# A change to a kernel

A Trainium2 kernel in raw Bass. Each change is traced through the code before it is run; then its result is given, and at the end why.

## The inputs

From the reference program:

~~~python
D_MODEL = 1024
BATCH = 1
SEQ = 256
DEPTH = 4
HEAD_DIM = 64
N_HEADS = D_MODEL // HEAD_DIM
D_FF = 2816
NORM_EPS = 1e-6
N_MIXERS = 3
REL_BUCKETS = 32
REL_MAX_DIST = 1024
QBLK = 128
A_KV_HEADS = 2
A_WINDOW = 128
B_KV_GROUPS = 4
CMP_LEN = 32
CMP_STRIDE = 16
CMP_HIDDEN = 256
SLC_BLK = 64
SLC_TOPK = 16
B_WINDOW = 512
B_QCHUNK = 128
MOBA_BLK = 256
MOBA_TOPK = 3
MOBA_QCHUNK = 64
NEG = -1e30
TINY = 1e-30
A_IN = N_HEADS * HEAD_DIM + 2 * A_KV_HEADS * HEAD_DIM
B_IN = N_HEADS * HEAD_DIM + 6 * B_KV_GROUPS * HEAD_DIM + 3 * N_HEADS
C_IN = 3 * N_HEADS * HEAD_DIM
N_A_LAYERS = (DEPTH + 2) // 3
N_B_LAYERS = (DEPTH + 1) // 3
N_C_LAYERS = DEPTH // 3
DEPTH_2 = 1
GRID_W = 64
N_Q_HEADS = 8
N_KV_HEADS = 2
GQA_GROUP = N_Q_HEADS // N_KV_HEADS
ATTN_W = N_Q_HEADS * HEAD_DIM
KV_W = N_KV_HEADS * HEAD_DIM
Q_BLOCK = 128
ROPE_THETA = 10000.0
SSD_HEAD_DIM = 64
SSD_HEADS = 8
SSD_W = SSD_HEADS * SSD_HEAD_DIM
SSD_GROUPS = 2
HEADS_PER_GROUP = SSD_HEADS // SSD_GROUPS
def setup_inputs(seed=0):
    out = dict(first_inputs(seed))
    for name, value in second_inputs(seed + 1).items():
        if name != "x":
            out[name + "_2"] = value
    return out
def setup_inputs(seed=0):
    import zlib
    import numpy as np
    out = dict(_drawn_inputs(seed))
    spreads = {}
    factors = {'norm_mix_w_2': 8.0,
     'b_gate_2': 8.0,
     'q_norm_w_2': 8.0,
     'k_norm_w_2': 8.0,
     'conv_b_2': 8.0,
     'dt_bias_2': 3.019,
     'd_skip_2': 81.421,
     'ssd_norm_w_2': 8.0,
     'norm_ffn_w_2': 7.272,
     'b_router_group_2': 8.0,
     'b_router_expert_2': 33.271}
    for name, (base, spread) in spreads.items():
        noise = np.random.default_rng([zlib.crc32(name.encode()), seed]).standard_normal(out[name].shape)
        drawn = base * np.exp(spread * noise) if base else spread * noise
        out[name] = __import__('jax').numpy.asarray(drawn.astype(out[name].dtype))
    for name, factor in factors.items():
        out[name] = (out[name] * factor).astype(out[name].dtype)
    return out
~~~

## The kernel

This version passes the check below. Parts that the changes do not touch are left out, as marked.

~~~python
from contextlib import ExitStack
import numpy as np
import concourse.bass as bass
from concourse import mybir
F32 = mybir.dt.float32
F32R = mybir.dt.float32r
I32 = mybir.dt.int32
ALU = mybir.AluOpType
ACT = mybir.ActivationFunctionType
AX = mybir.AxisListType.X
P = 128
SEQ = 256
# ... lines 13 to 53 left out
SLOTS = 5 * P
# ... lines 55 to 110 left out
    slots, units = [], []
# ... lines 112 to 116 left out
        for T in tiles:
# ... lines 118 to 196 left out
class Program:
# ... lines 198 to 209 left out
    def map_memory(self):
# ... lines 211 to 264 left out
        self.zc = mix("cmp_tokens", [P, 2, G_B, SEQ])
# ... lines 266 to 400 left out
                for _ in range(b["pairs"]):
                    self.fills.append(("split", split))
                    split += 1
                fill += b["pairs"]
                tile += b["tiles"]
                if kind == "moe":
                    b["slots"], b["units"] = expert_units()
                    b["items_before"] = item
            else:
                b["m"] = mixers
                mixers += 1
                b["attn"] = Attn(kind)
                b["loads"], b["items"] = self.mixer_layout(b)
                for q, it in enumerate(b["items"]):
                    it["by"] = "dve" if it["form"] == "T" else "act"
                    ev[it["by"]] += 1
                    it["ev"] = ev[it["by"]]
                for f, load in enumerate(b["loads"]):
                    last = max((q for q, it in enumerate(b["items"]) if it["fill"] == f), default=None)
                    if load[0] == "rows" and f != b["wo_fill"] + 1:
                        self.fills.append(("used", used))
                        used += 1
                    elif load[0] == "rows":
                        self.fills.append(("y", n))
                    else:
                        self.fills.append(("proj", item + last + 1))
                fill += len(b["loads"])
                item += len(b["items"])
                b["units"] = units_of(b)
                b["sunit0"], b["out0"] = sunit, outs
                unit += len(b["units"])
                sunit += sum(u["si"] is not None for u in b["units"])
                outs += len(b["units"])
                b["outs"] = outs
        self.gain_rows = []
        for b in self.blocks:
            g, kind = ins["norm_g"], b["kind"]
            if kind == "ffn":
                o = 4 * b["sub"]
                self.gain_rows.append(g[b["layer"], o, :])
                b["post_gain"] = g[b["layer"], o + 1:o + 2, :]
            elif kind in ("A", "B", "C"):
                self.gain_rows.append(g[b["layer"], 2, :])
                b["post_gain"] = g[b["layer"], 3:4, :]
            elif kind == "H":
                self.gain_rows.append(ins["norm_mix_w_2"][0, :])
            else:
                self.gain_rows.append(ins["norm_ffn_w_2"][0, :])
    def mixer_layout(self, b):
        ins, kind = self.ins, b["kind"]
        loads, items = [], []
        def cols(w, *ranges):
            loads.append(("cols", w, ranges))
            return len(loads) - 1
        def T(f, c0, dst, **kw):
            items.append(dict(form="T", fill=f, c0=c0, dst=dst, **kw))
        def N(f, c0, n, dsts, **kw):
            for a in range(NT):
                items.append(dict(form="N", fill=f, a=a, c0=c0, n=n, dst=dsts[a], **kw))
        def Q(f, r):
            T(f, 128 * (r % 4), self.qT[:, r, :])
        if kind == "A":
            w = ins["a_w_in"][b["j"]]
            kv = cols(w, (1024, 256))
            qs = [cols(w, (512 * c, 512)) for c in range(2)]
            T(kv, 0, None, both=0)
            Q(qs[0], 0)
            N(kv, 128, 128, [self.v[:, a, 0:128] for a in range(NT)])
            for r in range(1, 8):
                Q(qs[r // 4], r)
            b["ahead"] = 6
            b["steps"] = [[6], [7], [8], [9], [10]]
            b["zc_last"] = len(items)
            b["need_qk"] = [4, 6, 8, 10]
            b["need_v"] = [[2, 3]] * 4
            b["wo_step"] = 6
            wo = ins["a_w_out"][b["j"]]
        elif kind == "B":
            w = ins["b_w_in"][0]
            win = cols(w, (2048, 560))
# ... lines 481 to 512 stand in the diff
            w = ins["c_w_in"][0]
            vs, qs, ks = [], [], []
            vs.append(cols(w, (2 * D, 512)))
            for c in range(2):
                qs.append(cols(w, (512 * c, 512)))
                ks.append(cols(w, (D + 512 * c, 512)))
            vs.append(cols(w, (2 * D + 512, 512)))
            def K(r):
                T(ks[r // 4], 128 * (r % 4), self.kT[:, r, :])
            def V(c, a):
                items.append(dict(form="N", fill=vs[c], a=a, c0=0, n=512, dst=self.v[:, a, 512 * c:512 * c + 512]))
            Q(qs[0], 0), K(0), V(0, 0), V(0, 1), Q(qs[0], 1), K(1), Q(qs[0], 2)
            K(2), Q(qs[0], 3), K(3), Q(qs[1], 4), K(4), Q(qs[1], 5), K(5), V(1, 0)
            Q(qs[1], 6), K(6), Q(qs[1], 7), K(7), V(1, 1)
            b["ahead"] = 7
            b["zc_last"] = len(items)
            b["steps"] = [[7, 8], [9, 10], [11, 12], [13, 14], [15, 16], [17, 18], [19]]
            b["need_qk"] = [5, 9, 13, 18]
            b["need_v"] = [[2, 3]] * 2 + [[14, 19]] * 2
            b["wo_step"] = 7
            wo = ins["c_w_out"][0]
        else:
            w = ins["w_in_2"][0]
            c0 = H_QK + 128 + SSD_W
            f = cols(w, (c0, 4 * P))
            for t in range(4):
                T(f, t * P, None)
            f = cols(w, (c0 + 4 * P, 2 * P + 2 * SSD_H))
            for t in range(2):
                T(f, t * P, None)
            N(f, 2 * P, 2 * SSD_H, [self.dt[:, a, :] for a in range(NT)])
            f = cols(w, (H_QK, 128 + SSD_W))
            N(f, 128, SSD_W, [self.z[:, a, :] for a in range(NT)], silu=True)
            N(f, 0, 128, [self.v[:, a, 0:128] for a in range(NT)])
            f = cols(w, (0, H_QK))
            N(f, 0, H_Q, [self.qk[:, a, 0:H_Q] for a in range(NT)])
            N(f, H_Q, 128, [self.qk[:, a, H_Q:] for a in range(NT)])
            c0 += CONV_T * P + 2 * SSD_H
            for g in range(4):
                f = cols(w, (c0 + 512 * g, 512))
                N(f, 0, 512, [self.gates[:, a, 512 * g:512 * g + 512] for a in range(NT)], row=512 * g)
            b["ao_fill"] = len(loads)
            loads.append(("rows", ins["w_attn_o_2"][0], 0, 4))
            b["so_fill"] = len(loads)
            loads.append(("rows", ins["w_ssd_o_2"][0], 0, 4))
            wo = ins["w_out_2"][0]
        b["wo_fill"] = len(loads)
        for c in range(2):
            loads.append(("rows", wo, 4 * c, 4))
        return loads, items
    def link(self, engine, name, ins):
        self.chain[name] += 1
        sem = self.sem.chain_dve if name == "dve" else self.sem.chain_act
        ins.then_inc(sem, 1)
        engine.wait_ge(sem, self.chain[name])
    def plink(self, pool, ins):
        self.chain["pool"] += 1
        ins.then_inc(self.sem.mean_sq, 1)
        pool.wait_ge(self.sem.mean_sq, self.chain["pool"])
    def fill_of(self, b, f):
        n = b["fill0"] + f
        return n % RING, 16 * (n + 1)
def stream_weights(K, sp):
    ins = K.ins
    def wait_free(n):
        if n >= RING:
            how, k = K.fills[n - RING]
            if how == "split":
                sp.wait_ge(K.sem.dn_lo, 2 * (k + 1))
            elif how == "proj":
                sp.wait_ge(K.sem.proj, k)
            elif how == "y":
                sp.wait_ge(K.sem.y_done, 4 * (k + 1))
            else:
                sp.wait_ge(K.sem.slots_used, k + 1)
    def wait_landed(j, n):
        if n >= 1:
            sp.wait_ge(K.sem_raw[j], 16 * n)
    def slot_view(slot):
        return K.raw[:, slot, :]
# ... lines 593 to 670 left out
def mixer_parts(K, load, slot):
    cuts = [(0, 3), (3, 6), (6, 8)]
    if load[0] == "cols":
# ... lines 674 to 685 left out
def store_x(K, sp):
    out = K.out[0].rearrange("(a p) d -> p a d", p=P)
    for h, a in x_order(None):
        cols = slice(h * 512, (h + 1) * 512)
        sp.wait_ge(K.sem.x_right if h else K.sem.x_left, 2 * (len(K.blocks) - 1) + a + 1)
        sp.dma_start(out[:, a, cols], K.x[:, a, cols]).then_inc(K.sem.out_done, 16)
# ... lines 692 to 770 left out
def dve_add_left(K, dve, b, a, first):
    cols = slice(0, P) if first else slice(P, 512)
    x = K.x[:, a, cols]
    dve.wait_ge(K.sem.y_scaled, 4 * b["p"] + 2 * a + 1)
    dve.wait_ge(K.sem.r_post, NT * b["p"] + a + 1)
    K.nc.vector.scalar_tensor_tensor(out=x, in0=K.xs[:, a, cols], scalar=K.st[:, POST_R + a:POST_R + a + 1],
# ... lines 777 to 798 left out
    else:
        dve_gain_y(K, dve, prev, 0, 0)
        dve_gain_y(K, dve, prev, 1, 0)
        dve_add_left(K, dve, prev, 0, True)
        dve_add_left(K, dve, prev, 0, False)
        dve_add_right(K, dve, prev, 0)
        dve_gain_y(K, dve, prev, 0, 1)
        dve_gain_y(K, dve, prev, 1, 1)
        dve_add_left(K, dve, prev, 1, True)
        dve_add_left(K, dve, prev, 1, False)
def dve_update(K, dve, prev, b):
    if has_post(prev):
        dve_update_most(K, dve, prev)
        for a in range(0 if prev["kind"] == "ffn" else 1, NT):
            dve_add_right(K, dve, prev, a)
    else:
        for h, a in x_order(b):
            dve_add_plain(K, dve, prev, h, a)
def dve_low_h(K, dve, b, k):
    g = K.gcol[:, b["t"] * KT + k:b["t"] * KT + k + 1]
    dve.wait_ge(K.sem.hk_hi, KT * b["t"] + k + 1)
    K.nc.vector.scalar_tensor_tensor(out=K.hT_lo[:, k, :], in0=turned_k(K, k), scalar=g,
                                     in1=K.hT_hi[:, k, :].bitcast(F32), op0=ALU.mult, op1=ALU.subtract)\
        .then_inc(K.sem.hk_lo, 1)
def dve_into_folded(K, dve, prev, b):
    if prev is None:
        dve_lo_gu(K, dve, 0, b["fill0"] % RING, b["tile0"] + 1)
        for k in range(4):
            dve_low_h(K, dve, b, k)
        dve_start_rest(K, dve)
        for k in range(4, KT):
            dve_low_h(K, dve, b, k)
        dve_lo_gu(K, dve, 1, b["fill0"] % RING, b["tile0"] + 2)
    else:
        dve_update_most(K, dve, prev)
        dve_low_h(K, dve, b, 0)
        dve_low_h(K, dve, b, 1)
        if prev["kind"] == "ffn":
            dve_add_right(K, dve, prev, 0)
            dve_low_h(K, dve, b, 2)
        dve_add_right(K, dve, prev, 1)
        for k in range(3 if prev["kind"] == "ffn" else 2, KT):
            dve_low_h(K, dve, b, k)
    dve_lo_dn(K, dve, 0, b["fill0"] % RING, b["tile0"] + 1)
def act_into_turned(K, act, prev, b):
    f, T0, F0 = b["t"], b["tile0"], b["fill0"]
    def high(k):
        g = K.gcol[:, f * KT + k:f * KT + k + 1]
        act.wait_ge(K.sem.x_tr, KT * f + k + 1)
        K.nc.scalar.activation(K.hT_hi[:, k, :] if folds(b) else K.hT[:, k, :], turned_k(K, k), ACT.Copy, scale=g)\
            .then_inc(K.sem.hk_hi, 1)
    if prev is None:
        act.wait_ge(K.sem.raw_first, 32)
        K.nc.scalar.activation(K.gu_hi[:, 0, :, :], raw_gu(K, F0 % RING, 0), ACT.Copy).then_inc(K.sem.gu_hi, 1)
        act.wait_ge(K.sem.gcol, 1)
        for k in range(4):
            high(k)
        act_split_gu(K, act, 1, F0 % RING, 16 * (F0 + 1))
        for k in range(4, KT):
            high(k)
        for h, a in x_order(b):
            act_x_square(K, act, b, h, a)
        act_split_dn(K, act, 0, F0 % RING, 16 * (F0 + 1), None)
    else:
        if folds(b):
            act_split_dn(K, act, 0, F0 % RING, 16 * (F0 + 1), T0 - 1 if folds(prev) else None)
        for k in range(4):
            high(k)
        act_x_square(K, act, b, 0, 0)
        act_x_square(K, act, b, 0, 1)
        act_x_square(K, act, b, 1, 0)
        high(4)
        high(5)
        act_x_square(K, act, b, 1, 1)
        high(6)
        high(7)
    act.wait_ge(K.sem.r2_ps, f + 1)
    K.nc.scalar.activation(K.r2_bc[:, :], K.psum[:, 4, 0:SEQ], ACT.Copy).then_inc(K.sem.r2_bc, 1)
def turned_k(K, k):
    return K.psum[:, (4, 5, 6, 7, 1, 3, 4, 5)[k], (k // 4) * SEQ:(k // 4 + 1) * SEQ]
# ... lines 879 to 884 stand in the diff
def pe_turn_x(K, pe, b, h):
    if b["n"] == 0:
        pe.wait_ge(K.sem.consts_in, 16)
    if h == 1 and b["n"]:
        wait_x(K, pe, b, 1, 1)
    if h == 1 and not b["n"]:
        pe.wait_ge(K.sem.gcol, 2)
        if K.uses_bias:
            pe.wait_ge(K.sem.bias_sum, 1)
    for k0, k1 in ((0, 1), (1, 4)) if h == 0 and b["n"] else ((4 * h, 4 * h + 4),):
        for a in range(NT):
            if k0 == 0 and k1 == 1:
                pe.wait_ge(K.sem.x_first, 2 * (b["p"] - 1) + a + 1)
            else:
                wait_x(K, pe, b, h, a)
            for k in range(k0, k1):
                ins = K.nc.tensor.transpose(turned_k(K, k)[:, a * P:(a + 1) * P], K.x[:, a, k * P:(k + 1) * P], K.ident)
                if a == 1:
                    ins.then_inc(K.sem.x_tr, 1)
    if h == 0 and not b["n"]:
        pe_start_rest(K, pe)
def pe_rstd_rows(K, pe, b):
    pe.wait_ge(K.sem.r_pre, NT * (b["n"] + 1))
    for a in range(NT):
        ins = K.nc.tensor.matmul(K.psum[:, 4, a * P:(a + 1) * P],
                                 K.st[:, PRE_R + a:PRE_R + a + 1].to_broadcast([P, P]), K.ident,
                                 start=True, stop=True)
    ins.then_inc(K.sem.r2_ps, 1)
def pool_gains(K, pool, b):
    n = b["n"]
    nc = K.nc
    if has_post(b):
        if n:
            pool.wait_ge(K.sem.x_left, 2 * n)
            pool.wait_ge(K.sem.x_right, 2 * n)
        else:
            pool.wait_ge(K.sem.gcol, 1)
        nc.gpsimd.dma_start(K.gain[1][:, :], b["post_gain"].to_broadcast([P, D])).then_inc(K.sem.gain1, 16)
def raw_gu(K, slot, t):
    r = K.raw[:, slot, :] if isinstance(slot, int) else K.raw[:, bass.ds(slot, 1), :].rearrange("p a s -> p (a s)")
    return r[:, 0:2 * KT * PAIR].rearrange("p (k f) -> p k f", f=PAIR)[:, :, t * P:(t + 1) * P]
def raw_dn(K, slot, t):
    r = K.raw[:, slot, :] if isinstance(slot, int) else K.raw[:, bass.ds(slot, 1), :].rearrange("p a s -> p (a s)")
    o = 2 * KT * PAIR + t * D
    return r[:, o:o + D]
def act_split_gu(K, act, t, slot, landed):
    act.wait_ge(K.sem_raw[0], landed)
    act.wait_ge(K.sem_raw[1], landed)
    K.nc.scalar.activation(K.gu_hi[:, t, :, :], raw_gu(K, slot, t), ACT.Copy).then_inc(K.sem.gu_hi, 1)
def act_split_dn(K, act, t, slot, landed, dn_free):
    act.wait_ge(K.sem_raw[2], landed)
    if dn_free is not None:
        act.wait_ge(K.sem.down_done, dn_free)
    K.nc.scalar.activation(K.dn_hi[:, t, :], raw_dn(K, slot, t), ACT.Copy).then_inc(K.sem.dn_hi, 1)
def dve_lo_gu(K, dve, t, slot, done):
    dve.wait_ge(K.sem.gu_hi, done)
    K.nc.vector.tensor_tensor(K.gu_lo[:, t, :, :], raw_gu(K, slot, t), K.gu_hi[:, t, :, :].bitcast(F32),
                              ALU.subtract).then_inc(K.sem.gu_lo, 1)
def dve_lo_dn(K, dve, t, slot, done):
    dve.wait_ge(K.sem.dn_hi, done)
    K.nc.vector.tensor_tensor(K.dn_lo[:, t, :], raw_dn(K, slot, t), K.dn_hi[:, t, :].bitcast(F32),
                              ALU.subtract).then_inc(K.sem.dn_lo, 1)
def act_ffn(K, act, b):
    nc, T0, F0, n = K.nc, b["tile0"], b["fill0"], b["n"]
    def split_gu(t, slot, landed):
        act_split_gu(K, act, t, slot, landed)
    def split_dn(t, slot, landed, dn_free):
        act_split_dn(K, act, t, slot, landed, dn_free)
    def silu(t, done, free, first=False):
        gate, up = (0, 2) if first else (4 + 2 * t, 5 + 2 * t)
        act.wait_ge(K.sem.gate_done, done)
        if free is not None:
            act.wait_ge(K.sem.up_sum, free)
        nc.scalar.activation(K.cross[:, 0, :], K.psum[:, gate, SEQ:], ACT.Copy).then_inc(K.sem.gate_cross, 1)
        act.wait_ge(K.sem.gate_scaled, done)
        nc.scalar.activation(K.sg[:, t, :], K.sg[:, t, :], ACT.Silu).then_inc(K.sem.silu, 1)
        act.wait_ge(K.sem.gu_done, done)
        nc.scalar.activation(K.cross[:, 1, :], K.psum[:, up, SEQ:], ACT.Copy).then_inc(K.sem.up_cross, 1)
    s0, s1 = F0 % RING, (F0 + 1) % RING
    silu(0, T0 + 1, T0 if T0 else None, first=True)
# ... lines 965 to 984 left out
    after = K.blocks[n + 1] if n + 1 < len(K.blocks) else None
# ... lines 986 to 995 left out
def dve_ffn(K, dve, b):
    nc, T0, F0 = K.nc, b["tile0"], b["fill0"]
    def lo_gu(t, slot, done):
        dve_lo_gu(K, dve, t, slot, done)
    def lo_dn(t, slot, done):
        dve_lo_dn(K, dve, t, slot, done)
    def times_up(t, done, first=False):
        gate, up = (K.psum[:, 0, 0:SEQ], K.psum[:, 2, 0:SEQ]) if first else \
            (K.psum[:, 4 + 2 * t, 0:SEQ], K.psum[:, 5 + 2 * t, 0:SEQ])
        dve.wait_ge(K.sem.gate_cross, done)
        nc.vector.tensor_tensor(K.sg[:, t, :], gate, K.cross[:, 0, :], ALU.add).then_inc(K.sem.gate_sum, 1)
        dve.wait_ge(K.sem.gate_sum, done)
        nc.vector.tensor_tensor(K.sg[:, t, :], K.sg[:, t, :], K.r2_bc[:, :], ALU.mult).then_inc(K.sem.gate_scaled, 1)
        dve.wait_ge(K.sem.silu, done)
        nc.vector.tensor_tensor(K.sg[:, t, :], K.sg[:, t, :], K.r2_bc[:, :], ALU.mult).then_inc(K.sem.silu_scaled, 1)
        dve.wait_ge(K.sem.up_cross, done)
        nc.vector.tensor_tensor(K.us[:, t, :], up, K.cross[:, 1, :], ALU.add).then_inc(K.sem.up_sum, 1)
        dve.wait_ge(K.sem.up_sum, done)
        dve.wait_ge(K.sem.silu_scaled, done)
        nc.vector.tensor_tensor(K.hid[:, t, :], K.sg[:, t, :], K.us[:, t, :], ALU.mult).then_inc(K.sem.hid_done, 1)
    def lo_hid(t, done):
        dve.wait_ge(K.sem.hid_hi, done)
# ... lines 1018 to 1039 left out
    after = K.blocks[b["n"] + 1] if b["n"] + 1 < len(K.blocks) else None
# ... lines 1041 to 1050 left out
def pool_ffn(K, pool, b):
    nc, T0 = K.nc, b["tile0"]
    def high(t, done, dn_free):
        pool.wait_ge(K.sem.hid_done, done)
# ... lines 1055 to 1143 left out
    att, units, si = b["attn"], [], 0
# ... lines 1145 to 1153 left out
    before = {}
    for u, (a, quad, s) in enumerate(order):
        scored = s < 2
        units.append(dict(a=a, quad=quad, s=s, si=si if scored else None, q=u, u=u,
                          stage=(1, 0, 2)[s] if b["kind"] == "B" else 0, adds_to=before.get((a, quad)),
                          nk=N_CMP if not scored else SEQ if b["kind"] == "H" else P * (a + 1)))
        before[a, quad] = u
# ... lines 1161 to 1169 left out
def pe_mixer(K, pe, b):
    nc, att, units, items = K.nc, b["attn"], b["units"], b["items"]
# ... lines 1172 to 1197 left out
    def scores(x):
        if x["a"] == 0:
            wait_evac(K, pe, b, b["need_qk"][4 * x["stage"] + x["quad"]])
        if x["si"]:
            pe.wait_ge(K.sem.sbias, S0 + x["si"])
        for t in range(2):
            for half in range(2):
                hs = slice(half * HD, (half + 1) * HD)
                ins = nc.tensor.matmul(K.psum[:, half, t * SEQ:t * SEQ + x["nk"]],
                                       K.qT[hs, 2 * x["quad"] + t, x["a"] * P:(x["a"] + 1) * P],
                                       K.kT[hs, att.ktile(x["quad"], t, x["s"]), 0:x["nk"]],
                                       start=True, stop=True)
        ins.then_inc(K.sem.scores, 1)
    def transposes(x):
        u, h0 = x["u"], 4 * x["quad"]
        if u >= 1:
            pe.wait_ge(K.sem.pT_sb, U0 + u)
        if x["si"] is None:
            pe.wait_ge(K.sem.pc, NT)
            for r in range(4):
                ins = nc.tensor.transpose(K.psum[0:N_CMP, 4, r * P:(r + 1) * P],
                                          K.pc[:, x["a"], h0 + r, :], K.ident)
        else:
            pe.wait_ge(K.sem.psc, S0 + x["si"] + 1)
            for j in range(x["nk"] // P):
                for r in range(4):
                    ins = nc.tensor.transpose(K.psum[:, 4 + j, r * P:(r + 1) * P],
                                              K.SQ(x)[:, r, j * P:(j + 1) * P], K.ident)
        ins.then_inc(K.sem.pT, 1)
    def values(x):
        u, quad = x["u"], x["quad"]
        pe.wait_ge(K.sem.pT_sb, U0 + u + 1)
        if u >= 2:
            pe.wait_ge(K.sem.oT_sb, Q0 + u - 1)
        if x["si"] is not None:
            wait_evac(K, pe, b, b["need_v"][4 * x["stage"] + quad][x["a"]])
        bank, nj = 6 + u % 2, x["nk"] // P
        for half in range(2):
            out = K.psum[half * HD:(half + 1) * HD, bank, 0:2 * P]
            def probs(j, n=P):
                return K.PT[0:n, u % 2, j, half * 2 * P:(half + 1) * 2 * P]
            if x["si"] is None:
                ins = nc.tensor.matmul(out, K.vcb[0:N_CMP, quad, :], probs(0, N_CMP), start=True, stop=True)
            elif att.gqa:
                v0 = att.vcol(quad, half, x["s"])
                for j in range(nj):
                    ins = nc.tensor.matmul(out, K.v[:, j, v0:v0 + HD], probs(j), start=j == 0, stop=j == nj - 1)
            else:
                for t in range(2):
                    v0 = att.vcol(quad, 2 * t + half, 0)
                    for j in range(nj):
                        ins = nc.tensor.matmul(out[:, t * P:(t + 1) * P], K.v[:, j, v0:v0 + HD],
                                               probs(j)[:, t * P:(t + 1) * P], start=j == 0, stop=j == nj - 1)
        ins.then_inc(K.sem.oPV, 1)
    def output(c, a, half):
        slot = wait_fill(b["wo_fill"] + c)
        w = K.raw[:, slot, 0:4 * D].rearrange("p (r n) -> p r n", r=4)
        for r in range(4):
            ins = nc.tensor.matmul(K.psum[:, 2 * a + half, :], K.oT[:, 4 * c + r, a * P:(a + 1) * P],
                                   w[:, r, half * 512:(half + 1) * 512], start=4 * c + r == 0, stop=4 * c + r == 7)
        return ins
    first_half = [(1, 0), (1, 1), (0, 0), (0, 1)]
    def output_first(g):
        a, half = first_half[g]
        if g == 0:
            pe.wait_ge(K.sem.oT_sb, b["outs"] - 4)
            wait_evac(K, pe, b, len(items) - 1)
            wait_evac(K, pe, b, len(items) - 2)
        if g == 2:
            pe.wait_ge(K.sem.sbias, S0 + len(scored_units(b)))
        ins = output(0, a, half)
        if g == 3:
            ins.then_inc(K.sem.slots_used, 1)
    keep_clock(K, KEEP_LAST)
    pe_turn_x(K, pe, b, 0)
    for k in range(KT):
        if k == 3:
            pe.wait_ge(K.sem.hk_hi, KT * turn + k + 1)
            pe_turn_x(K, pe, b, 1)
        pe.wait_ge(K.sem.hk_hi, KT * turn + k + 1)
        for q in range(2):
            ins = product(q, k)
            if k == KT - 1:
                ins.then_inc(K.sem.proj, 1)
    pe_rstd_rows(K, pe, b)
# ... lines 1283 to 1302 stand in the diff
    for a in range(NT):
        pe.wait_ge(K.sem.oT_sb, Q0 + 1 + max(x["u"] for x in units if x["a"] == a))
        for half in range(2):
            output(1, a, half).then_inc(K.sem.y_done, 1)
def dve_mixer(K, dve, b):
    nc, kind, units, items = K.nc, b["kind"], b["units"], b["items"]
    U0, S0, Q0 = b["unit0"], b["sunit0"], b["out0"]
    scored = scored_units(b)
    def evacuate_turned(q):
        it, bank = items[q], item_bank(b, q)
        if it["form"] != "T":
            return
        dve.wait_ge(K.sem.proj, b["item0"] + q + 1)
        if it.get("zc") is not None:
            kv, c = it["zc"]
            for h in range(2):
                src, r2 = K.psum[h * HD:(h + 1) * HD, bank, 0:SEQ], K.r2_bc[h * HD:(h + 1) * HD, :]
                nc.vector.tensor_tensor(K.zc[0:HD, kv, 2 * c + h, :], src, r2, ALU.mult)
                ins = nc.vector.tensor_tensor(K.zc[HD:P, kv, 2 * c + h, 0:SEQ - 1], src[:, 1:SEQ], r2[:, 1:SEQ],
                                              ALU.mult)
        elif it.get("both") is not None:
            for h in range(2):
                for to in range(2):
                    ins = nc.vector.tensor_tensor(K.kT[to * HD:(to + 1) * HD, it["both"] + h, :],
                                                  K.psum[h * HD:(h + 1) * HD, bank, 0:SEQ],
                                                  K.r2_bc[h * HD:(h + 1) * HD, :], ALU.mult)
        else:
            ins = nc.vector.tensor_tensor(it["dst"], K.psum[:, bank, 0:SEQ], K.r2_bc[:, :], ALU.mult)
        ins.then_inc(K.sem.evac_dve, 1)
    def biased(x):
        i, nk, hs = x["si"], x["nk"], slice(4 * x["quad"], 4 * x["quad"] + 4)
        src = K.psum[:, 0:2, :].rearrange("p b (h k) -> p (b h) k", h=2)[:, :, 0:nk]
        dst = K.SQ(x)
        dve.wait_ge(K.sem.scores, S0 + i + 1)
        if i >= 4:
            dve.wait_ge(K.sem.pT, U0 + scored[i - 4]["u"] + 1)
        if kind == "A" and x["a"] == 1:
            nc.vector.scalar_tensor_tensor(out=dst[:, :, 0:P], in0=src[:, :, 0:P], scalar=SCALE,
                                           in1=K.biasA[:, hs, :], op0=ALU.mult, op1=ALU.add)
            nc.vector.scalar_tensor_tensor(out=dst[:, :, P:], in0=src[:, :, P:], scalar=SCALE,
                                           in1=K.bias[:, hs, P:], op0=ALU.mult, op1=ALU.add)\
                .then_inc(K.sem.sbias, 1)
        else:
            nc.vector.scalar_tensor_tensor(out=dst, in0=src, scalar=SCALE, in1=K.bias[:, hs, SEQ - nk:],
                                           op0=ALU.mult, op1=ALU.add).then_inc(K.sem.sbias, 1)
        dve.wait_ge(K.sem.sbias, S0 + i + 1)
        m = K.am[:, i % RINGS, :]
        K.link(dve, "dve", nc.vector.tensor_reduce(out=m, in_=dst, axis=AX, op=ALU.max))
        if kind == "A":
            K.link(dve, "dve", nc.vector.tensor_tensor(m, m, K.sink[:, b["j"], hs], ALU.max))
            K.link(dve, "dve", nc.vector.tensor_tensor(K.se[:, i % RINGS, :], K.sink[:, b["j"], hs], m, ALU.subtract))
        nc.vector.tensor_scalar(m, m, -1.0, None, ALU.mult).then_inc(K.sem.smax, 1)
    def coefficients(x):
        i = x["si"]
        dve.wait_ge(K.sem.sexp, S0 + i + 1)
        d, co = K.den[:, i % RINGS, :], K.coef[:, i % RINGS, :]
        if kind == "A":
            K.link(dve, "dve", nc.vector.tensor_tensor(d, d, K.se[:, i % RINGS, :], ALU.add))
        K.link(dve, "dve", nc.vector.tensor_scalar(d, d, TINY, None, ALU.max))
        if kind == "B":
            h0 = 4 * x["quad"]
            gate = K.bgate[:, x["a"], 3 * h0:3 * h0 + 12].rearrange("p (t h c) -> p h t c", t=2, c=3)
            K.link(dve, "dve", nc.vector.reciprocal(d, d))
            nc.vector.tensor_tensor(co.rearrange("p (h t) -> p h t", h=2), d.rearrange("p (h t) -> p h t", h=2),
                                    gate[:, :, :, 1 + x["s"]], ALU.mult).then_inc(K.sem.coef, 1)
        else:
            nc.vector.reciprocal(co, d).then_inc(K.sem.coef, 1)
    def copy_out(x):
        dve.wait_ge(K.sem.oPV, U0 + x["u"] + 1)
        dst = K.oT[:, 2 * x["quad"]:2 * x["quad"] + 2, x["a"] * P:(x["a"] + 1) * P]
        src = K.psum[:, 6 + x["u"] % 2, 0:2 * P].rearrange("p (t s) -> p t s", t=2)
        if x["adds_to"] is not None:
            dve.wait_ge(K.sem.oT_sb, Q0 + x["adds_to"] + 1)
            ins = nc.vector.tensor_tensor(dst, src, dst, ALU.add)
        else:
            ins = nc.vector.tensor_copy(dst, src)
        ins.then_inc(K.sem.oT_sb, 1)
    dve.wait_ge(K.sem.r2_bc, b["t"] + 1)
    for q in range(b["ahead"]):
        evacuate_turned(q)
# ... lines 1383 to 1389 stand in the diff
            biased(scored_in_step(b, j))
        for q in b["steps"][j] if j < len(b["steps"]) else ():
# ... lines 1392 to 1399 stand in the diff
    scored = scored_units(b)
    def evacuate_tokens(q):
        it = items[q]
        if it["form"] != "N":
            return
        act.wait_ge(K.sem.proj, b["item0"] + q + 1)
        r2 = K.st[:, PRE_R + it["a"]:PRE_R + it["a"] + 1]
        nc.scalar.activation(it["dst"], K.psum[:, item_bank(b, q), 0:it["n"]], ACT.Sigmoid if it.get("gate") else ACT.Copy,
                             scale=r2).then_inc(K.sem.evac_act, 1)
    def exps(x):
        i = x["si"]
        act.wait_ge(K.sem.smax, S0 + i + 1)
        for r in range(4):
            s = K.SQ(x)[:, r, 0:x["nk"]]
            ins = nc.scalar.activation(s, s, ACT.Exp, bias=K.am[:, i % RINGS, r:r + 1],
                                       accum_out=K.den[:, i % RINGS, r:r + 1])
        if kind == "A":
            ins = nc.scalar.activation(K.se[:, i % RINGS, :], K.se[:, i % RINGS, :], ACT.Exp)
        ins.then_inc(K.sem.sexp, 1)
    def copy_pT(x):
        u = x["u"]
        act.wait_ge(K.sem.pT, U0 + u + 1)
        if u >= 2:
            act.wait_ge(K.sem.oPV, U0 + u - 1)
        if x["si"] is None:
            ins = nc.scalar.activation(K.PT[0:N_CMP, u % 2, 0, :], K.psum[0:N_CMP, 4, :], ACT.Copy)
        else:
            nj = x["nk"] // P
            ins = nc.scalar.activation(K.PT[:, u % 2, 0:nj, :], K.psum[:, 4:4 + nj, :], ACT.Copy)
        ins.then_inc(K.sem.pT_sb, 1)
    for q in range(b["ahead"]):
        evacuate_tokens(q)
    for j in range(len(units) + 2):
        if j >= 2:
            copy_pT(units[j - 2])
        if scored_in_step(b, j):
            exps(scored_in_step(b, j))
        for q in b["steps"][j] if j < len(b["steps"]) else ():
            evacuate_tokens(q)
        if kind == "B":
            act_compress(K, act, b, j - b["cmp_step"])
    act.wait_ge(K.sem.oT_sb, b["outs"])
def pool_mixer(K, pool, b):
    S0 = b["sunit0"]
    for x in scored_units(b):
        pool.wait_ge(K.sem.coef, S0 + x["si"] + 1)
        s = K.SQ(x)
        K.nc.gpsimd.tensor_tensor(s, s, K.coef[:, x["si"] % RINGS, :].unsqueeze(2).to_broadcast([P, 4, x["nk"]]),
                                  ALU.mult).then_inc(K.sem.psc, 1)
def bias_chunks(K):
    full = K.bias[:, :, :].rearrange("p h s -> p (h s)")
    window = K.biasA[:, :, :].rearrange("p h s -> p (h s)")
    return [t[:, o:o + 512] for t, n in ((full, NH * SEQ), (window, NH * P)) for o in range(0, n, 512)]
def pe_bias(K, pe):
    pe.wait_ge(K.sem.bias_in, 32)
    for i, chunk in enumerate(bias_chunks(K)):
        if i >= 2:
            pe.wait_ge(K.sem.bias_turned, i - 1)
        K.nc.tensor.matmul(K.psum[:, 4 + i % 2, :], K.cst[:, C_REV:C_REV + P], chunk, start=True, stop=True)\
            .then_inc(K.sem.bias_product, 1)
    pe.wait_ge(K.sem.bias_turned, len(bias_chunks(K)))
def act_bias(K, act):
    for i, chunk in enumerate(bias_chunks(K)):
        act.wait_ge(K.sem.bias_product, i + 1)
        K.nc.scalar.activation(chunk, K.psum[:, 4 + i % 2, :], ACT.Copy).then_inc(K.sem.bias_turned, 1)
def pool_compress_loads(K, pool, b):
    nc, ins = K.nc, K.ins
    if b["n"]:
        pool.wait_ge(K.sem.y_done, 4 * b["n"])
    with nc.allow_non_contiguous_dma(reason="position table, 2048 elements"):
        for kv in range(2):
            nc.gpsimd.dma_start(K.cpos[:, kv, :], ins["b_cmp_pos"][0, kv].rearrange("(l t) d -> (t d) l", t=2))\
                .then_inc(K.sem.cmp_small, 16)
    for kv in range(2):
        nc.gpsimd.dma_start(K.cw2[:, kv, :, :], ins["b_cmp_w2"][0, kv].rearrange("(j p) d -> p j d", p=P))\
            .then_inc(K.sem.cmp_small, 16)
def dve_compress(K, dve, b, step):
    nc = K.nc
    def link(i):
        K.link(dve, "dve", i)
    def wide(x):
        return x.unsqueeze(2).to_broadcast([P, NH, N_CMP])
    if step == -1:
        dve.wait_ge(K.sem.cmp_small, 64)
        wait_evac(K, dve, b, b["zc_last"])
        for kv in range(2):
            z = K.zc[:, kv, :, :]
# ... lines 1487 to 1618 left out
def pe_hybrid(K, pe, b):
    nc, att, units, items = K.nc, b["attn"], b["units"], b["items"]
# ... lines 1621 to 1732 left out
    def values(x):
        u = x["u"]
        pe.wait_ge(K.sem.pT_sb, U0 + u + 1)
        if u == 0:
            pe.wait_ge(K.sem.h_yss, NT)
            wait_evac(K, pe, b, 11)
        if u >= 2:
            pe.wait_ge(K.sem.oT_sb, Q0 + u - 1)
        for half in range(2):
            out = K.psum[half * HD:(half + 1) * HD, 6 + u % 2, 0:2 * P]
            v0 = att.vcol(x["quad"], half, 0)
            for j in range(NT):
                ins = nc.tensor.matmul(out, K.v[:, j, v0:v0 + HD], K.PT[:, u % 2, j, half * 2 * P:(half + 1) * 2 * P],
                                       start=j == 0, stop=j == NT - 1)
        ins.then_inc(K.sem.oPV, 1)
# ... lines 1748 to 1801 left out
    for j in range(len(units) + 2):
# ... lines 1803 to 1808 left out
        if j >= 2:
            values(units[j - 2])
# ... lines 1811 to 1835 left out
def dve_hybrid(K, dve, b):
    nc, units, items = K.nc, b["units"], b["items"]
# ... lines 1838 to 1942 left out
    def copy_out(x):
        dve.wait_ge(K.sem.oPV, U0 + x["u"] + 1)
        nc.vector.tensor_copy(K.oT[:, 2 * x["quad"]:2 * x["quad"] + 2, x["a"] * P:(x["a"] + 1) * P],
                              K.psum[:, 6 + x["u"] % 2, 0:2 * P].rearrange("p (t s) -> p t s", t=2))\
            .then_inc(K.sem.oT_sb, 1)
# ... lines 1948 to 2005 left out
    for j in range(len(units) + 2):
# ... lines 2007 to 2015 left out
        if j >= 2:
            copy_out(units[j - 2])
# ... lines 2018 to 2036 left out
    nc, units, items = K.nc, b["units"], b["items"]
# ... lines 2038 to 2158 left out
def pe_route(K, pe, b):
# ... lines 2160 to 2185 left out
    for big in (True, False):
        for k in range(KT):
            if k >= 4:
                pe.wait_ge(K.sem.e_h_lo, k - 3 if big else k + 1)
            cols = slice(0, SEQ) if big else slice(SEQ, SLOTS)
            for a in range(NT):
                for part in (K.xg_hi, K.xg_lo):
                    ins = nc.tensor.matmul(gathered(K, k, big), part[:, a, k * P:(k + 1) * P], K.place[:, a, cols],
# ... lines 2194 to 2216 left out
def dve_route(K, dve, b):
# ... lines 2218 to 2240 left out
    def first_max(v, m, hot, tmp, t1, done=None):
# ... lines 2242 to 2246 left out
        if done is None:
            link(ins)
        else:
            ins.then_inc(done, 1)
# ... lines 2251 to 2340 left out
def act_experts(K, act, b):
    nc, T0, units, F0 = K.nc, b["tile0"], b["units"], b["fill0"]
# ... lines 2343 to 2349 left out
    def y_high(T, done):
        act.wait_ge(K.sem.down_done, T0 + done)
# ... lines 2352 to 2373 left out
                             scale=K.ws[:, x["T"], 4:5]).then_inc(K.sem.silu, 1)
# ... lines 2375 to 2384 left out
    nc, T0, units, F0 = K.nc, b["tile0"], b["units"], b["fill0"]
# ... lines 2386 to 2401 left out
        for T in range(SLOTS // P):
# ... lines 2403 to 2436 left out
    nc, T0, units = K.nc, b["tile0"], b["units"]
# ... lines 2438 to 2457 left out
            ins = nc.tensor.matmul(out, tokens(x["T"], k)[0], weight(K.ge_lo, k), start=False, stop=k == KT - 1)
# ... lines 2459 to 2466 left out
        u, T = x["u"], x["T"]
# ... lines 2468 to 2494 left out
    for T in range(4):
# ... lines 2496 to 2521 left out
        for T in range(4):
# ... lines 2523 to 2526 left out
    for T in range(4):
# ... lines 2528 to 2707 left out
~~~

## The check

Each version is built for the chip and then run in the instruction-level simulator with its race detector on. The run must end, and the outputs must be finite and agree with the reference within bounds. A version can fail by a data race, a semaphore race, a deadlock, NaN or inf, wrong values, a read of memory that it has not written, or a refusal by the build. The simulator fills memory that was never written with NaN and refuses most reads of bytes that still belong to an earlier tile.

## Change 1, to the kernel above

~~~diff
--- before.py
+++ after.py
@@ -481,32 +481,32 @@
             qs = [cols(w, (0, 512))]
             kvc = cols(w, (1024, 512))
             qs.append(cols(w, (512, 512)))
+            slc = cols(w, (1536, 512))
             b["w1_fill"] = len(loads)
             for kv in range(2):
                 loads.append(("rows", ins["b_cmp_w1"][0, kv], 0, CMP_ROW_TILES))
-            slc = cols(w, (1536, 512))
             T(win, 0, None, both=4)
             Q(qs[0], 0)
             N(win, 512, 48, [self.bgate[:, a, :] for a in range(NT)], gate=True)
             N(win, 256, 256, [self.v[:, a, 256:512] for a in range(NT)])
             T(win, 128, None, both=6)
-            for r in range(1, 6):
-                Q(qs[r // 4], r)
+            for r in range(1, 4):
+                Q(qs[0], r)
             for c in range(2):
                 T(kvc, 128 * c, None, zc=(0, c))
-            for r in range(6, 8):
-                Q(qs[r // 4], r)
-            for c in range(2):
-                T(kvc, 256 + 128 * c, None, zc=(1, c))
+            Q(qs[1], 4), Q(qs[1], 5)
+            T(kvc, 256, None, zc=(1, 0))
+            Q(qs[1], 6), Q(qs[1], 7)
+            T(kvc, 384, None, zc=(1, 1))
             T(slc, 0, None, both=0)
             N(slc, 256, 256, [self.v[:, a, 0:256] for a in range(NT)])
             T(slc, 128, None, both=2)
             b["ahead"] = 9
-            b["steps"] = [[9], [10], [11], [12, 13], [14], [15], [16, 17], [18], [19], [20], [21]]
-            b["need_qk"] = [7, 9, 11, 15, 18, 18, 21, 21]
+            b["steps"] = [[9], [10], [11], [12, 13], [14], [15, 16], [17], [18], [19], [20], [21]]
+            b["need_qk"] = [7, 9, 13, 16, 18, 18, 21, 21]
             b["need_v"] = [[4, 5]] * 4 + [[19, 20]] * 4
             b["zc_last"] = 17
-            b["cmp_step"] = 8
+            b["cmp_step"] = 9
             b["wo_step"] = 22
             wo = ins["b_w_out"][0]
         elif kind == "C":
@@ -879,6 +879,7 @@
 KEEP_LAST, KEEP_TURN, KEEP_MIX = 5, 1, 17
 E_KEEP = (5, 6)
 KEEP_FIRST = 6
+BEHIND = 3
 def keep_clock(K, count, bank=7):
     for _ in range(count):
         K.nc.tensor.matmul(K.psum[:, bank, SEQ:2 * SEQ], K.ident, K.cst[:, 0:SEQ], start=True, stop=True)
@@ -1283,20 +1284,20 @@
     for q in range(2, b["ahead"]):
         project(q)
     done = 0
-    for j in range(len(units) + 2):
+    for j in range(len(units) + BEHIND):
         if scored_in_step(b, j):
             scores(scored_in_step(b, j))
-        if j >= 2:
+        if 2 <= j < len(units) + 2:
             transposes(units[j - 2])
         for q in b["steps"][j] if j < len(b["steps"]) else ():
             project(q)
         if b["kind"] == "B":
             pe_compress(K, pe, b, j - b["cmp_step"])
-        if j >= b["wo_step"] and done < 4:
+        if j > b["wo_step"] and done < 4:
             output_first(done)
             done += 1
-        if j >= 2:
-            values(units[j - 2])
+        if j >= BEHIND:
+            values(units[j - BEHIND])
     while done < 4:
         output_first(done)
         done += 1
@@ -1383,7 +1384,7 @@
     dve.wait_ge(K.sem.bias_turned, len(bias_chunks(K)))
     if kind == "B":
         wait_evac(K, dve, b, 3)
-    for j in range(len(units) + 2):
+    for j in range(len(units) + BEHIND):
         if scored_in_step(b, j - 1):
             coefficients(scored_in_step(b, j - 1))
         if scored_in_step(b, j):
@@ -1392,8 +1393,8 @@
             evacuate_turned(q)
         if kind == "B":
             dve_compress(K, dve, b, j - b["cmp_step"])
-        if j >= 2:
-            copy_out(units[j - 2])
+        if j >= BEHIND:
+            copy_out(units[j - BEHIND])
 def act_mixer(K, act, b):
     nc, kind, units, items = K.nc, b["kind"], b["units"], b["items"]
     U0, S0 = b["unit0"], b["sunit0"]
~~~

### Trace

1. The hunks in order.
 - Kind B of `mixer_layout`: the `slc` load moves ahead of the two `w1` loads; items 10 to 17 are reordered (`qT`, `zc`); `steps`, `need_qk` and `cmp_step` (8 to 9) change.
 - A module constant `BEHIND = 3`.
 - `pe_mixer`: the loop is one trip longer, `transposes` is bounded, `output_first` starts one step later, and `values` runs on `units[j - 3]` (PSUM 6/7, PT).
 - `dve_mixer`: the loop is one trip longer.
 - `dve_mixer`: `copy_out` runs on `units[j - 3]` (PSUM 6/7, oT).

2. Item numbers for B. 0 is T win both=4; 1 is Q0; 2 and 3 are gates; 4 and 5 are v 256:512; 6 is both=6; 7, 8, 9 are Q1 to Q3; 10 and 11 are zc(0,0) and zc(0,1); 12 and 13 are Q4 and Q5; 14 is zc(1,0); 15 and 16 are Q6 and Q7; 17 is zc(1,1); 18 is both=0; 19 and 20 are v 0:256; 21 is both=2. `ahead` covers 0 to 8, and `steps` lists 9 to 21 once each, in order. Every index keeps its form: 10 to 18 were all "T" before and still are. The counts `it["ev"]` for DVE and ACT are therefore unchanged.

3. Does `need_qk` name the right items? Scores read `K.qT[hs, 2 * x["quad"] + t, ...]`. Quad 0 needs Q0 and Q1 (item 7), quad 1 Q2 and Q3 (item 9), quad 2 Q4 and Q5 (item 13), quad 3 Q6 and Q7 (item 16). The list reads 7, 9, 13, 16. Stage 1 keeps 18, 18, 21, 21 for the slc keys. `need_v` keeps 4, 5 and 19, 20. The literal 3 in `wait_evac(K, dve, b, 3)` is still the last gate item. `zc_last` 17 is zc(1,1), behind 10, 11 and 14 on the DVE count. All the data waits close.

4. Can a score wait for an item projected later on the same queue? The printed `order` is cut, so the exact step is not visible. If the window units run in quad order with two units per quad, quad 2 is met at j=4; item 13 is in `steps[3]`. Quad 3 is met at j=6; item 16 is in `steps[5]`. Stage 1 is met at j=8; 18 is in `steps[7]`. Stage 1 quad 2 is met at j=12; 21 is in `steps[10]`. Item 13 is projected at the step where it stood before, and 16 is in the same step as old item 15, so neither need is later than the old one by step except quad 2 (old item 11, step 2). Under that natural order it closes.

5. The weight ring. New fills: win 0, q0 1, kvc 2, q1 3, slc 4, w1 5 and 6, wo 7 and 8. `fills` gets "proj" with the last item of each column load and "used" for w1, w1, wo0, the same order as before; `slots_used` is counted in that same order. Column fills release at items 6, 9, 17, 16, 21. `RING` is not printed. With 3 slots, slc waits for item 9, w1_0 for item 17 (j=6), w1_1 for item 16, wo0 for item 21 (j=10), wo1 for the first w1 use. Each release precedes the step that needs the new fill. With 4 slots slc, w1_0 and wo0 wait for earlier items still. Compress begins its PE work at j=9, after item 17. No cycle shows.

6. The delayed values. At trip j PE runs scores(j), transposes(j-2), project, compress, values(j-3).
 - j=2: transposes(0), no values. j=3: transposes(1) waits `pT_sb` U0+1; values(0) waits U0+1.
 - j=4: transposes(2) waits U0+2; ACT `copy_pT(1)` has u=1 and no `oPV` wait, so it arrives.
 - ACT `copy_pT(2)` waits `oPV` U0+1, that is values(0), issued at j=3. In general `copy_pT(u)` waits for values(u-2), issued at PE trip u+1, one trip before transposes(u) at u+2 finishes PE's earlier duties.
 No loop closes, and PT has two slots: slot u%2 is rewritten only after values(u-2) has completed.

7. PSUM banks 6 and 7. values(u) waits `oT_sb` Q0+u-1, so copy_out(u-2) has finished with that bank. copy_out(u-2) sits in DVE trip u+1 and values(u) in PE trip u+3. Banks 4 and 5 are still guarded by `pT_sb` U0+u before transposes(u). These are completion semaphores on engine instructions, which is what the Trainium skill's PSUM page requires for the bank guard. `copy_out` with `adds_to` still waits for the earlier unit's `oT_sb`.

8. The last trips. B has four quads, two a and three s: 24 units. j runs 0 to 26; transposes stops at j=25 (unit 23), values and copy_out reach unit 23 at j=26. ACT's loop to 25 does `copy_pT(23)`. With A's 8 units the last values is unit 7 at j=10. `scored_in_step` is asked for larger j; its body is cut, though it already answered j beyond the units before. ACT calls compress only to step 16 where it once reached 17; the body is cut, but pc must exist before the compressed transposes, well below that.

9. `output_first`. In B it starts at j=23 and waits `oT_sb` outs-4, units 0 to 19. values(19) was issued at j=22 and copy_out(19) is DVE trip 22. A starts at 7: values(3) at j=6. C starts at 8: values(4) at j=7. The wait is met by earlier PE work in each. In A and C banks 2 and 3 are covered by waits for the last two items; banks 0 and 1 are covered by the total `sbias`. The final `output(1, ...)` waits for every copy_out, so banks 6 and 7 are free for the next block.

10. Is compress now too late? `transposes` of an unscored unit waits `pc` at NT and precedes `pe_compress` in the trip. If those units are 16 to 23, the first is met at j=18. PE has then run compress steps up to 8 (old: 9), ACT up to 8, and DVE may reach step 9 before stopping at copy_out(15). If pc needs a later step, PE would hang. The step numbers inside compress are cut, as is `order`. Nothing printed shows that step 9 on PE is needed, so this stays an open possibility.

11. Compress against PSUM. Its banks are cut. Its place relative to values is kept: step s previously followed values(s+5) (j=s+8, last j-3) and still does (j=s+9, last j-4). Relative to the projections it is later by a step, which can only ease a bank shared with them. Relative to scores and transposes it shifts by one.

12. The hybrid keeps its own loops with `j - 2` on PE and DVE together, so the constant does not split that pair. `BEHIND` is defined at module level before any call.

13. Weighing. The riskiest new access is the rewrite of PT and of banks 6/7 behind the extra lag, closed by `pe.wait_ge(K.sem.oT_sb, Q0 + u - 1)` and `act.wait_ge(K.sem.oPV, U0 + u - 1)`. The only remaining fault candidate is a deadlock on `pc` from `cmp_step` 9, which no printed line establishes. The forecast is a pass.

Verdict before the run: it passes the check (chance of passing: 73 in 100).

### Result

The version passed the check. It also gave the right result on a Trainium2 chip.

## Why change 1 passed

A near version deadlocked:

~~~text
DeadlockException: Deadlock detected!
simulate(): machine quiescent with 12 timeline(s) still parked — deadlock:
  Core 0: PE waits for DVE, DVE waits for PE.
  The program has branches, so an instruction said to be still to come may never run.
  Core 0: PE is stuck at I-9221 (EventSemaphore, just before kernel.py:1257): oT_sb (Sem166) is 3 and must be >= 4. DVE I-4759 (TensorCopy, kernel.py:1379) would add 1, but DVE is stuck at it; 48 more instructions would add to it.
[cut]
~~~

From that version to this one:

~~~diff
--- before.py
+++ after.py
@@ -1294,5 +1294,5 @@
         if b["kind"] == "B":
             pe_compress(K, pe, b, j - b["cmp_step"])
-        if j >= b["wo_step"] and done < 4:
+        if j > b["wo_step"] and done < 4:
             output_first(done)
             done += 1
~~~

The rule comes from the code. PE runs its own instructions in order, so it must issue `values(u)` before it waits for the `oT_sb` count that `copy_out(u)` produces.

The delay moves `values` from `units[j - 2]` to `units[j - BEHIND]`, and `output_first(done)` stands before it in the trip. Its first call waits `oT_sb` at `b["outs"] - 4`.

Kind A has 8 units and `wo_step` 6. With `if j > b["wo_step"]` the wait falls at j=7. By then values(3) has been issued, at j=6, so copy_out(3) can bring the block to four. For B the wait covers units 0 to 19. It falls at j=23, after values(19) at j=22.

The near version has `j >= b["wo_step"]`. In A at j=6 PE then waits for four counts before it issues values(3). The message shows this: "oT_sb (Sem166) is 3 and must be >= 4", with DVE stuck at the TensorCopy that would add one. That pair is likely unit 3 of the first A block. By the same count B would stop at j=22 (not run). C would not: at j=7 values(3) is already issued.

The older kernel's `>=` was safe because `values` ran on `j - 2`: at j=6, values(3) had been issued at j=5.

The trace in hindsight. Step 9 decided it: "A starts at 7: values(3) at j=6", and the same count for B (23 against 22) and C (8, with values(4) at 7). Step 4 rested on a guessed unit order, since `order` is cut. Step 10 assumed that the unscored units are 16 to 23, and the compress bodies are left out; its open doubt about `pc` with `cmp_step` 9 is settled by the pass, as are the ring doubt of step 5 with `RING` not printed and the cut compress banks of step 11. Step 13 named PT and banks 6 and 7 as riskiest, while the near run shows the tight place is the `output_first` wait.

To carry over. When a pipeline stage is delayed by a trip, recount every wait in the same engine's loop that stands before that stage and needs its result, per block kind: the first trip of the wait must come after the trip that issues the last needed unit.
